# A change to a kernel

A Trainium2 kernel in raw Bass. Each change is traced through the code before it is run; then its result is given, and at the end why.

## The inputs

From the reference program:

~~~python
D_MODEL = 1024
BATCH = 1
SEQ = 512
DEPTH = 1
HEAD_DIM = 64
ATTN_HEADS = 8
ATTN_W = ATTN_HEADS * HEAD_DIM
CONV_W = 256
MEM_HEADS = 4
MEM_W = MEM_HEADS * HEAD_DIM
MIX_W = ATTN_W + CONV_W + MEM_W
N_MEM = 256
DILATED_PATTERNS = ((128, 1), (512, 4), (2048, 16))
ROPE_THETA = 500000.0
ROT_DIM = HEAD_DIM // 4
CONV_K = 31
FFN_CONV_K = 3
D_FF = 2816
IN_COLS = 3 * ATTN_W + 2 * CONV_W + MEM_W
SPLITS = (ATTN_W, 2 * ATTN_W, 3 * ATTN_W, 3 * ATTN_W + 2 * CONV_W)
NORM_EPS = 1e-6
NEG_INF = -1e30
DEPTH_2 = 2
FOX_HEADS = 8
NSA_HEADS = 8
NSA_KV_HEADS = 2
NSA_GROUP = NSA_HEADS // NSA_KV_HEADS
CMP_BLOCK = 32
CMP_STRIDE = 16
CMP_HIDDEN = 4 * HEAD_DIM
SEL_BLOCK = 64
SEL_TOPK = 16
WINDOW = 512
Q_BLOCK = 128
ROPE_DIM = HEAD_DIM // 4
D_FF_2 = 4 * D_MODEL
RMS_EPS = 1e-6
FORGET_BIAS_INIT = 3.0
FORCE_SCORE = 1e6
NEG_BIG = -1e30
FOX_W = FOX_HEADS * HEAD_DIM
NSA_W = NSA_HEADS * HEAD_DIM
KV_W = NSA_KV_HEADS * HEAD_DIM
D_IN = sum(SPLITS_2)
def setup_inputs(seed=0):
    out = dict(first_inputs(seed))
    for name, value in second_inputs(seed + 1).items():
        if name != "x":
            out[name + "_2"] = value
    return out
def setup_inputs(seed=0):
    import zlib
    import numpy as np
    out = dict(_drawn_inputs(seed))
    spreads = {}
    factors = {'mix_norm_g': 6.98,
     'mem_norm_g': 8.0,
     'q_norm_g': 8.0,
     'k_norm_g': 8.0,
     'mq_norm_g': 8.0,
     'mk_norm_g': 8.0,
     'conv_dw_b': 4.167,
     'conv_ln_g': 6.126,
     'conv_ln_b': 7.287,
     'ffn_norm_g': 3.717,
     'ffn_dw_b': 3.722,
     'norm_mix_2': 7.44,
     'b_forget_2': 5.378,
     'cmp_pos_2': 8.0,
     'cmp_b1_2': 8.0,
     'cmp_b2_2': 8.0,
     'norm_mlp_2': 3.831,
     'norm_final_2': 2.867}
    for name, (base, spread) in spreads.items():
        noise = np.random.default_rng([zlib.crc32(name.encode()), seed]).standard_normal(out[name].shape)
        drawn = base * np.exp(spread * noise) if base else spread * noise
        out[name] = __import__('jax').numpy.asarray(drawn.astype(out[name].dtype))
    for name, factor in factors.items():
        out[name] = (out[name] * factor).astype(out[name].dtype)
    return out
~~~

## The kernel

This version passes the check below. Parts that the changes do not touch are left out, as marked.

~~~python
import numpy as np
import concourse.bass as bass
from concourse import mybir
from contextlib import ExitStack
P = 128
S = 512
D = 1024
DC = D // P
HD = 64
NMEM = 256
CONV_K, CONV_W = 31, 256
HALO = CONV_K // 2
FF1, FF2 = 2816, 4096
LAYERS = 2
CMP_LEN, CMP_STEP = 32, 16
NCMP = (S - CMP_LEN) // CMP_STEP + 1
EPS = 1e-6
BIG = 1e30
TT = S // P
RING = 3
B_IN1, B_OUT1, B_UP1, B_DOWN1 = 0, 22, 30, 74
DOWN1_BLOCKS = 3
B_L = B_DOWN1 + DC * DOWN1_BLOCKS
IN1_ORDER = [("ga", 0), ("gg", 0), ("ga", 1), ("gg", 1), ("v", 0), ("q", 0), ("k", 0), ("v", 1), ("q", 1), ("k", 1),
             ("km", 0), ("q", 2), ("k", 2), ("km", 1), ("q", 3), ("k", 3), ("vm", 0), ("qm", 0), ("v", 2), ("qm", 1),
             ("vm", 1), ("v", 3)]
IN1_TAPS = {5: 5, 6: 3, 7: 3, 8: 6, 9: 3, 10: 3, 11: 5, 12: 3, 13: 3, 14: 5, 15: 3, 16: 3, 17: 6, 18: 5, 19: 6}
IN2, TURNS, GATES, BOTH, OUT2, UPDOWN = 0, 7, 31, 47, 55, 63
LAYER_BLOCKS = UPDOWN + 64
NBLOCKS = B_L + LAYERS * LAYER_BLOCKS
_PAR = [("mix_g", 8), ("mem_g", 8), ("q_g", 1), ("k_g", 1), ("mq_g", 1), ("mk_g", 1), ("inv_freq", 1),
# ... lines 32 to 41 left out
NPAR = _at
EARLY = PAR["ffn_g"][0]
def build(nc, xT, memT, positions, wstream, params, fconst, bconst, lncount, trig2, out):
    dt = mybir.dt
    f32, f32r, bf16 = dt.float32, dt.float32r, dt.bfloat16
    ALU, ACT, AX = mybir.AluOpType, mybir.ActivationFunctionType, mybir.AxisListType
    ctx = ExitStack()
    with ctx:
        KIB = 1024
        base = 16512
        def at(name, shape, dtype, offset):
            return nc.alloc_sbuf_tensor_at(name, [P, *shape], dtype, offset=base + offset)
        def sem(name):
            return ctx.enter_context(nc.semaphore(name))
# ... lines 56 to 61 left out
        R = 84 * KIB
        T = R + 88 * KIB
# ... lines 64 to 74 left out
        sqm = at("sqm", [2, NMEM], f32, R + 83 * KIB)
        accm = at("accm", [NMEM], f32, R + 85 * KIB)
        conv_acc = at("conv_acc", [2, S], f32, R + 47 * KIB)
        lnc = at("lnc", [TT, S], f32, R + 67 * KIB)
        srow = at("srow", [4, S], f32, R + 51 * KIB)
        vt1 = at("vt1", [2, S], f32, R + 75 * KIB)
        cos1 = at("cos1", [S], f32, R + 79 * KIB)
        sin1 = at("sin1", [S], f32, R + 81 * KIB)
        mem_x = at("mem_x", [DC, NMEM], f32, R)
        mn_hi = at("mn_hi", [DC, NMEM], f32r, R + 51 * KIB)
        mn_lo = at("mn_lo", [DC, NMEM], f32r, R + 59 * KIB)
        angle = at("angle", [3, 32], f32, R + 32 * KIB)
        pos_i = at("pos_i", [32], dt.int32, R + 33 * KIB)
        pos_f = at("pos_f", [32], f32, R + 34 * KIB)
        trig = at("trig", [2, 32], f32, R + 35 * KIB)
# ... lines 90 to 101 left out
        gates = at("gates", [TT, 24], f32, R + 50 * KIB + 512)
# ... lines 103 to 131 left out
        prow = at("prow", [4, S], f32, T)
# ... lines 133 to 135 left out
        Q = T + 16 * KIB
# ... lines 137 to 140 left out
        bc = at("bc", [2 * P + 4 * 248 + 8 * P], bf16, Q)
# ... lines 142 to 144 left out
        cols = at("cols", [4, 64], f32, Q + 32)
        cmpc = at("cmpc", [4, TT, 8], f32, Q + 32 + 1024)
# ... lines 147 to 155 left out
        def pcol(name, i=0, n=1):
            a = PAR[name][0] + i
            return par[:, a:a + n]
        ps = [ctx.enter_context(nc.psum_tensor(f"bank{i}", [P, S], f32)) for i in range(8)]
# ... lines 160 to 162 left out
        mem_loaded, par_loaded, mask_loaded, pos_loaded, lnc_loaded = (
            sem(n) for n in ("mem_loaded", "par_loaded", "mask_loaded", "pos_loaded", "lnc_loaded"))
        norm_sq, norm_sum, norm_rt, norm_hi, norm_lo = (
            sem(n) for n in ("norm_sq", "norm_sum", "norm_rt", "norm_hi", "norm_lo"))
        par_early, fc_loaded, norm_cols = sem("par_early"), sem("fc_loaded"), sem("norm_cols")
        norm_acc, norm_ri, norm_row = sem("norm_acc"), sem("norm_ri"), sem("norm_row")
# ... lines 169 to 176 left out
        trig_angle, trig_filled, trig_packed, trig_ready = (
            sem(n) for n in ("trig_angle", "trig_filled", "trig_packed", "trig_ready"))
        norm_gx = sem("norm_gx")
        scored, row_min, row_exp, p_scaled, p_turned, p_kept, pv_done = (
            sem(n) for n in ("scored", "row_min", "row_exp", "p_scaled", "p_turned", "p_kept",
                             "pv_done"))
        conv_taps, ln_sum, ln_centred, ln_sq, ln_rt, ln_full, ln_hi, ln_lo = (
            sem(n) for n in ("conv_taps", "ln_sum", "ln_centred", "ln_sq", "ln_rt", "ln_full", "ln_hi", "ln_lo"))
# ... lines 185 to 197 left out
        TAKER = {"q": "dve", "k": "dve", "qm": "act", "km": "act", "v": "act", "vm": "act", "ga": "dve",
# ... lines 199 to 201 left out
        def tile(kind, i, block, n, bank=None):
            who = TAKER[kind]
            taken[who] += 1
            tiles.append((kind, i, block, n, len(tiles) % 4 if bank is None else bank, who, taken[who]))
            return len(tiles) - 1
        IN1 = []
        for n, (kind, i) in enumerate(IN1_ORDER):
            IN1.append(tile(kind, i, B_IN1 + n, 1, n if n < 4 else (n - 4) % 3))
        QK = {t: e for e, t in enumerate(t for t in IN1 if tiles[t][0] in ("q", "k", "qm", "km"))}
        ROPE = {t: n for n, t in enumerate(t for t in IN1 if tiles[t][0] in ("q", "k"))}
        TURNED = {t: n for n, t in enumerate(t for t in IN1 if tiles[t][0] in ("v", "vm"))}
        def tokens(t):
            return NMEM if tiles[t][0] in ("km", "vm") else S
        OUT1 = [tile("add", m, B_OUT1 + m, 1) for m in range(DC)]
        UP1 = [tile(("fg", "fu")[i % 2], i // 2, B_UP1 + i, 1) for i in range(44)]
        DN1 = [tile("add", m, B_DOWN1 + DOWN1_BLOCKS * m, DOWN1_BLOCKS) for m in range(DC)]
# ... lines 218 to 220 left out
        V_SEQ = {4: 0, 5: 1, 0: 2, 1: 3, 2: 4, 3: 5}
        LIN = []
# ... lines 223 to 230 left out
            ph["gates"] = [tile("sig", n, o + GATES + n, 1, 3) for n in range(16)]
# ... lines 232 to 237 left out
                ph[f"down{half}"] = [tile("add", m, u + 16 + 2 * m, 2) for m in range(DC)]
            LIN.append(ph)
        def idx_of_rope(t):
            return tiles[t][1] + (4 if tiles[t][0] == "kr" else 0)
        def filled(t):
            return tiles[t][2] + tiles[t][3]
        def took(t):
            return (act_took if tiles[t][5] == "act" else dve_took), tiles[t][6]
        def first_sq(c):
            return sq[:, 0, :] if c == 0 else sq[:, 1, :] if c == DC - 1 else ps[6 + c % 2][:, :]
        NORM_AFTER = {2: OUT1, 3: DN1, 4: LIN[0]["out"], 5: LIN[0]["down1"], 6: LIN[1]["out"], 7: LIN[1]["down1"]}
        SCALED = {}
        for t in IN1[0:4] + UP1 + [t for ph in LIN for t in ph["in"] if tiles[t][0] in ("gate", "kz", "cmp", "v")]:
            SCALED[t] = len(SCALED) + 1
        NORM_G = {0: "mix_g", 1: "mem_g", 2: "ffn_g", 3: "norm_mix0", 4: "norm_mlp0", 5: "norm_mix1",
                  6: "norm_mlp1", 7: "norm_final"}
        T_ORDER = (0, 2, 1, 3)
        U1 = ([("b1", 2 * p + r, t) for p in range(4) for t in range(TT) for r in range(2)]
              + [("mem", 2 * p + r, t) for p in range(2) for t in range(TT) for r in range(2)])
        UF = [("fox", 2 * p + r, t) for p in range(4) for t in T_ORDER for r in range(2)]
        UN = [(k, p + 4 * r, t) for p in range(4) for t in T_ORDER for k in ("sel", "win") for r in range(2)]
        units, FIRST = list(U1), {"b1": 0}
# ... lines 260 to 264 left out
        NU = len(units)
        def width(u):
            kind, _, t = units[u][:3]
            return S if kind == "b1" else NMEM if kind == "mem" else P * (t + 1)
        LIN_OF = {FIRST["fox", l]: l for l in range(LAYERS)}
        GATED = ("sel", "win")
        def col_of(u):
            return (u + 16) % 64
        def s_bank(u):
            first = (2, 7, 0, 1) if units[u][3:] == (0,) else (0, 1, 2, 7)
            return ps[first[u % 4]]
        def output(u):
            kind, h, t = units[u][:3]
            cols_ = slice(t * P, (t + 1) * P)
            if kind in ("b1", "mem"):
                c = h // 2 + (6 if kind == "mem" else 0)
                return mix_hi[:, c, cols_], mix_lo[:, c, cols_]
            if kind == "fox":
                return ya_hi[:, h // 2, cols_], ya_lo[:, h // 2, cols_]
            return yn_hi[:, h % 4, cols_], yn_lo[:, h % 4, cols_]
        def outputs_before(u):
            return sum(1 for v in range(0, u, 2) if units[v][0] != "sel")
        RUNS = [(RING, B_L + TURNS), (B_L + TURNS + 24, B_L + LAYER_BLOCKS + TURNS),
# ... lines 288 to 290 left out
        def _(sp):
            sp.dma_start(w_raw[:, 0, :], wstream[0]).then_inc(w_loaded[0], 16)
            for n in range(4):
                sp.dma_start(x[:, 2 * n:2 * n + 2, :], xT[:, 2 * n:2 * n + 2, :]).then_inc(x_loaded[n], 16)
            for s in range(1, RING):
                sp.dma_start(w_raw[:, s, :], wstream[s]).then_inc(w_loaded[s], 16)
            sp.dma_start(mem_x[:, :, :], memT).then_inc(mem_loaded, 16)
            def load(slot, b, unsplit_before=False):
                if unsplit_before:
                    sp.wait_ge(blocks_done, b + (1 - RING))
                else:
                    sp.wait_ge(w_split, b + (1 - RING))
                sp.dma_start(w_raw[:, slot, :], wstream[b]).then_inc(w_loaded[slot], 16)
            for b0, b1 in RUNS:
                with sp.Fori(0, (b1 - b0) // RING) as turn:
                    for j in range(RING):
                        load((b0 + j) % RING, turn * RING + (b0 + j))
                for b in range(b0 + (b1 - b0) // RING * RING, b1):
# ... lines 309 to 315 left out
            def split(slot, loads, b, first=False):
                pool.wait_ge(w_loaded[slot], loads * 16)
                if not first:
                    pool.wait_ge(blocks_done, b + (1 - RING))
                nc.gpsimd.tensor_tensor(w_hi[:, slot, :], w_raw[:, slot, :], zeros,
                                        ALU.add).then_inc(w_rounded, 1)
                pool.wait_ge(w_rounded, b + 1)
                nc.gpsimd.tensor_tensor(w_lo[:, slot, :], w_raw[:, slot, :], w_hi[:, slot, :].bitcast(f32),
                                        ALU.subtract).then_inc(w_split, 1)
# ... lines 325 to 331 left out
            def split_run(b0, b1):
                with pool.Fori(0, (b1 - b0) // RING) as turn:
                    for j in range(RING):
                        split((b0 + j) % RING, turn + ((b0 + j) // RING + 1), turn * RING + (b0 + j))
                for b in range(b0 + (b1 - b0) // RING * RING, b1):
                    split(b % RING, b // RING + 1, b)
# ... lines 338 to 351 left out
        def _(pe):
# ... lines 353 to 404 left out
            def norm_spread(n, cols_=S):
                pe.wait_ge(norm_ri, max(n, 1))
                for t in range(cols_ // P):
                    col = ri[:, t:t + 1]
                    mm = nc.tensor.matmul(ps[7][:, t * P:(t + 1) * P], bass.AP(col.tensor, col.offset, [col.ap[0], [0, P]]),
                                          ident, start=True, stop=True)
                mm.then_inc(norm_row, 1)
            def norm(n):
                norm_mean(n)
                norm_spread(n)
            def linear_pair(ta, tb, ready, n=None):
                for c in range(DC):
                    linear(ta, hn_hi, hn_lo, S, DC, ready, part=(c, c + 1))
                    linear(tb, hn_hi, hn_lo, S, DC, part=(c, c + 1))
                    if n is not None and c == 3:
                        norm_mean(n)
                if n is not None:
                    norm_spread(n)
            def turn_tile(src, bank, n, rows=P):
                for t in range(n):
                    mm = nc.tensor.transpose(ps[bank][:, t * rows:(t + 1) * rows], src[0:rows, t * P:(t + 1) * P],
                                             ident[0:rows, 0:rows])
                return mm
            def rotate(n, src, cols_=S):
                if 0 < n <= len(ROPE):
                    pe.wait_ge(rope_sum, n)
                elif n:
                    pe.wait_ge(roped, n - len(ROPE))
                nc.tensor.matmul(ps[5][:, 0:cols_], rot, src, start=True, stop=True).then_inc(rotated, 1)
            def scores(i, u0, freed):
                kind, w = units[i][0], width(i)
                for u in (i, i + 1):
                    _, h, t = units[u][:3]
                    if u - u0 < 4:
                        pe.wait_ge(*freed[u - u0])
                    else:
                        pe.wait_ge(row_min if units[u - 4][0] == "b1" else row_exp, u - 3)
                    if kind == "fox":
                        nc.tensor.matmul(s_bank(u)[:, 0:w], headsel[0:96, h, :], c3[0:96, 0:w], start=True, stop=False)
# ... lines 444 to 459 left out
            def turn(j, u0):
                for u in (j, j + 1):
                    pe.wait_ge(p_scaled, u + 1)
                    if u - 2 >= u0:
                        pe.wait_ge(p_kept, u - 1)
                    for c in range(width(u) // P):
                        mm = nc.tensor.transpose(ps[4 + u % 2][:, c * P:(c + 1) * P],
                                                 prow[:, u % 4, c * P:(c + 1) * P], ident)
                    mm.then_inc(p_turned, 1)
# ... lines 469 to 496 left out
            def attend(u0, u1, freed, gates_from=None, gate_tiles=()):
                for i in range(u0, u1 + 6, 2):
                    gated_ = gates_from is not None and i >= gates_from
                    if gated_ and u0 <= i - 4 < u1:
                        turn(i - 4, u0)
                    if u0 < i < u1:
                        if units[i] == ("mem", 0, 0):
                            pe.wait_ge(qk_final, len(QK))
                        scores(i, u0, freed)
                    if not gated_ and u0 <= i - 4 < u1:
                        turn(i - 4, u0)
                    if i - 6 >= u0:
                        if i - 6 == gates_from:
                            pe.wait_ge(cmp_kept, 2 * (LIN_OF[u0] + 1))
                        values(i - 6)
                    if i < u1 and gated_:
                        for u in (i, i + 1):
                            t = units[u][2]
                            nc.tensor.matmul(s_bank(u)[:, t * P:width(u)], identb, causal, start=False,
                                             stop=True).then_inc(scored, 1)
                    for n in (i, i + 1):
                        if u0 == 0:
                            between1(n)
                        elif n < gates_from:
                            compressed(u0, n - u0)
                        elif n < u1:
                            c = 2 * (n - gates_from)
                            if c == 0:
                                pe.wait_ge(c_kept, TT * (LIN_OF[u0] + 1))
                            linear(gate_tiles[c // 8], hn_hi, hn_lo, S, DC, part=(c % 8, c % 8 + 2))
            def conv_mean():
                pe.wait_ge(conv_taps, 2 * CONV_K)
                for c in range(2):
                    mm = nc.tensor.matmul(ps[3][:, :], mean256, conv_acc[:, c, :], start=c == 0, stop=c == 1)
                mm.then_inc(ln_sum, 1)
            def conv_variance():
                pe.wait_ge(ln_sq, 2)
                for t in range(TT):
                    for c in range(2):
                        mm = nc.tensor.matmul(ps[3][:, t:t + 1], sqc[:, c, t * P:(t + 1) * P], mean256[:, 0:1],
                                              start=c == 0, stop=c == 1)
                mm.then_inc(ln_sum, 1)
            def between1(i):
                if i == 4:
                    pe.wait_ge(ln_ri, 1)
                    for t in range(TT):
                        col = lni[:, t:t + 1]
                        mm = nc.tensor.matmul(ps[3][:, t * P:(t + 1) * P],
                                              bass.AP(col.tensor, col.offset, [col.ap[0], [0, P]]), ident,
                                              start=True, stop=True)
                    mm.then_inc(ln_row, 1)
# ... lines 548 to 567 left out
            for i in range(len(IN1) + 2):
# ... lines 569 to 596 left out
                if 0 <= i - 1 < len(IN1):
# ... lines 598 to 610 left out
                    if t in TURNED:
                        pe.wait_ge(*took(t))
                        if TURNED[t]:
                            pe.wait_ge(v_kept, TURNED[t])
                        turn_tile(vt1[:, TURNED[t] % 2, :], 6, w // P).then_inc(v_turned, 1)
                if 0 <= i - 2 < len(IN1) and IN1[i - 2] in QK:
                    t = IN1[i - 2]
                    e = QK[t]
# ... lines 619 to 731 left out
        def _(act):
            A = nc.scalar.activation
            act.dma_start(par[:, 0:EARLY], params[:, 0:EARLY]).then_inc(par_early, 16)
            act.dma_start(fc[:, :], fconst).then_inc(fc_loaded, 16)
            def norm_first(n, src, hi):
                for c in range(DC):
                    if n == 0 and c % 2 == 0:
                        act.wait_ge(x_loaded[c // 2], 16)
                    if n == 0 and c == 0:
                        act.wait_ge(par_early, 16)
                    A(hi[:, c, :], src[:, c, :], ACT.Identity, scale=pcol(NORM_G[n], c)).then_inc(norm_hi, 1)
                    if n == 0 and c % 2 == 1:
                        if c > 1:
                            act.wait_ge(norm_lo, c - 1)
                        A(ps[5][:, :], src[:, c, :], ACT.Identity, scale=pcol(NORM_G[n], c)).then_inc(norm_gx, 1)
            def norm_first_squares(n, src):
                for c in range(DC):
                    if n == 0 and c >= 3:
                        act.wait_ge(norm_acc, c - 2)
                    elif n and c >= 2:
                        act.wait_ge(norm_acc, (DC - 2) * n + max(c - 2, 1))
                    A(first_sq(c) if n == 0 else sqm[:, c % 2, :], src[:, c, :], ACT.Square).then_inc(norm_sq, 1)
            def norm_first_root(n, cols_=S):
                act.wait_ge(norm_sum, n + 1)
                A(rt[:, 0:cols_ // P], ps[7][:, 0:cols_ // P], ACT.Sqrt, bias=pcol("eps")).then_inc(norm_rt, 1)
            def norm(n, src):
                for c in range(DC):
                    act.wait_ge(dve_took, tiles[NORM_AFTER[n][c]][6])
                    if c >= 2:
                        act.wait_ge(norm_acc, (DC - 2) * n + max(c - 2, 1))
                    else:
                        act.wait_ge(norm_sum, n)
                    A(sq[:, c % 2, :], src[:, c, :], ACT.Square).then_inc(norm_sq, 1)
                act.wait_ge(norm_sum, n + 1)
                A(rt[:, 0:TT], ps[7][:, 0:TT], ACT.Sqrt, bias=pcol("eps")).then_inc(norm_rt, 1)
            def norm_ahead(n, ts_):
                for c in range(DC):
                    act.wait_ge(dve_took, tiles[ts_[c]][6])
                    A(hn_hi[:, c, :], x[:, c, :], ACT.Identity, scale=pcol(NORM_G[n], c)).then_inc(norm_hi, 1)
                    if c >= 2:
                        act.wait_ge(norm_acc, (DC - 2) * n + max(c - 2, 1))
                    else:
                        act.wait_ge(norm_sum, n)
                    A(sq[:, c % 2, :], x[:, c, :], ACT.Square).then_inc(norm_sq, 1)
                act.wait_ge(norm_sum, n + 1)
                A(rt[:, 0:TT], ps[7][:, 0:TT], ACT.Sqrt, bias=pcol("eps")).then_inc(norm_rt, 1)
                act.wait_ge(norm_row, n)
                A(rs[:, :], ps[7][:, :], ACT.Copy).then_inc(rs_kept, 1)
            def exp_row(u):
                kind, w = units[u][0], width(u)
                act.wait_ge(row_min, u + 1)
                src = srow[:, u % 4, :] if kind == "b1" else s_bank(u)[:, 0:w]
                A(prow[:, u % 4, 0:w], src, ACT.Exp, scale=-1.0, bias=cols[:, 0, col_of(u):col_of(u) + 1],
                  accum_out=cols[:, 1, col_of(u):col_of(u) + 1]).then_inc(row_exp, 1)
            def keep_turned(u):
                act.wait_ge(p_turned, u + 1)
                A(pT[:, u % 4, 0:width(u)], ps[4 + u % 2][:, 0:width(u)], ACT.Copy).then_inc(p_kept, 1)
            def attend(u0, u1, gates_from=None, gate_tiles=()):
                for i in range(u0, u1 + 4, 2):
                    for n in (i, i + 1):
                        if gates_from is not None and n < gates_from:
                            compressed(u0, n - u0)
                        g = -1 if gates_from is None else (n - gates_from) // 4 - 1
                        if 0 <= g < len(gate_tiles) and (n - gates_from) % 4 == 0:
                            act.wait_ge(*took(gate_tiles[g]))
                            A(sg[:, g, :], sg[:, g, :], ACT.Tanh, scale=0.5).then_inc(gated, 1)
                    for r in range(2):
                        if i - 4 >= u0:
                            keep_turned(i - 4 + r)
                        if 0 < i < u1:
                            exp_row(i + r)
            def compressed(u0, n):
                t, step = n // 8, n % 8
                done = TT * LIN_OF[u0] + t
                if step == 3:
                    act.wait_ge(c_shift, done + 1)
                    if t:
                        act.wait_ge(c_turned, done)
                    A(cprob[:, :, 0:NCMP], crow[:, 0:8 * NCMP].rearrange("p (h n) -> p h n", h=8), ACT.Exp,
                      scale=-1.0).then_inc(c_exp, 1)
                if step == 5:
                    act.wait_ge(c_turned, done + 1)
                    A(cprobT[:, t, :], ps[3][:, 0:256], ACT.Copy).then_inc(c_kept, 1)
            norm_first(0, x, hn_hi)
            act.dma_start(pos_i[:, :], positions).then_inc(pos_loaded, 16)
            act.dma_start(par[:, EARLY:], params[:, EARLY:]).then_inc(par_loaded, 16)
            norm_first_squares(0, x)
            act.wait_ge(mem_loaded, 16)
            norm_first(1, mem_x, mn_hi)
            norm_first_root(0)
            act.wait_ge(norm_row, 1)
            A(rs[:, :], ps[7][:, :], ACT.Copy).then_inc(rs_kept, 1)
            act.dma_start(lnc[:, :, :], lncount).then_inc(lnc_loaded, 16)
            act.dma_start(bc[:, :], bconst).then_inc(mask_loaded, 16)
            for i in range(len(IN1) + 1):
                if i == len(IN1) - 1:
                    for c in range(2):
                        act.wait_ge(ln_centred, c + 1)
                        A(sqc[:, c, :], conv_acc[:, c, :], ACT.Square).then_inc(ln_sq, 1)
                    act.wait_ge(ln_sum, 2)
                    A(lnr[:, :], ps[3][:, 0:TT], ACT.Sqrt, bias=pcol("eps")).then_inc(ln_rt, 1)
                if i == len(IN1):
                    for u in range(2):
                        exp_row(u)
                if i == 2:
                    norm_first_squares(1, mem_x)
                    act.wait_ge(trig_angle, 1)
                    A(trig[:, :, :], angle[:, 0:2, :], ACT.Sin).then_inc(trig_packed, 1)
                    act.wait_ge(trig_packed, 1)
                    act.wait_ge(trig_filled, 2)
                    for n, full in enumerate((sin1, cos1)):
                        for row in (0, 8, 64, 72):
                            act.dma_start(full[row:row + 8, :].rearrange("f (a j) -> f a j", a=16),
                                          trig[:, n, :]).then_inc(trig_ready, 16)
                if i == 6:
                    norm_first_root(1, NMEM)
                if i < len(IN1):
# ... lines 849 to 1004 left out
        def _(dve):
            V = nc.vector
            chain = [0]
            def link(ins):
                chain[0] += 1
                ins.then_inc(dve_chain, 1)
                dve.wait_ge(dve_chain, chain[0])
            def norm_add(n, c, cols_=S):
                dve.wait_ge(norm_sq, DC * n + c + 1)
                if c > 1:
                    dve.wait_ge(norm_acc, (DC - 2) * n + c - 1)
                run, q_ = (accm, sqm) if n == 1 else (acc, sq)
                V.tensor_tensor(run[:, 0:cols_], q_[:, 0, 0:cols_] if c == 1 else run[:, 0:cols_],
                                first_sq(c) if n == 0 else q_[:, c % 2, 0:cols_], ALU.add).then_inc(norm_acc, 1)
            def norm_inverse(n, cols_=S):
                dve.wait_ge(norm_rt, n + 1)
                V.reciprocal(ri[:, 0:cols_ // P], rt[:, 0:cols_ // P]).then_inc(norm_ri, 1)
            def scale(t):
                dve.wait_ge(blocks_done, filled(t))
                bank = ps[tiles[t][4]]
                V.tensor_tensor(bank[:, :], bank[:, :], rs[:, :], ALU.mult).then_inc(rs_applied, 1)
            def norm(n, src):
                norm_inverse(n)
                dve.wait_ge(norm_row, n)
                for c in range(DC):
                    V.scalar_tensor_tensor(out=yout[:, c, :], in0=src[:, c, :], scalar=pcol(NORM_G[n], c), in1=ps[7][:, :],
                                           op0=ALU.mult, op1=ALU.mult).then_inc(out_full, 1)
            def norm_low(n, src, hi, lo):
                for c in range(DC):
                    dve.wait_ge(norm_hi, DC * n + c + 1)
                    V.scalar_tensor_tensor(out=lo[:, c, :], in0=src[:, c, :], scalar=pcol(NORM_G[n], c),
                                           in1=hi[:, c, :].bitcast(f32), op0=ALU.mult, op1=ALU.subtract).then_inc(norm_lo, 1)
            def norm_columns(n, cols_=S):
                a, b = (0, TT) if n == 0 else (TT, TT + cols_ // P)
                dve.wait_ge(norm_rt, n + 1)
                V.tensor_scalar(cols[:, 3, a:b], ps[7][:, 0:b - a], EPS, EPS, ALU.add, ALU.mult)
                V.reciprocal(cols[:, 2, a:b], rt[:, 0:b - a]).then_inc(norm_cols, 1)
            taps = [0]
            def conv_tap():
# ... lines 1044 to 1061 left out
            def between1(i):
                if i == 6:
                    dve.wait_ge(ln_row, 1)
                    for c in range(2):
                        V.scalar_tensor_tensor(out=lny[:, c, :], in0=conv_acc[:, c, :], scalar=pcol("ln_g", c),
                                               in1=ps[3][:, :], op0=ALU.mult, op1=ALU.mult).then_inc(ln_full, 1)
            def compressed(u0, n):
# ... lines 1069 to 1078 left out
                if step == 3:
# ... lines 1080 to 1082 left out
                    if t == 0:
                        vb = bass.AP(valid0.tensor, valid0.offset, [valid0.ap[0], [0, 8], [1, NCMP]])
                        link(V.tensor_tensor(pr, pr, vb, ALU.mult))
                    link(V.reciprocal(cmpc[:, 2, t, :], cmpc[:, 1, t, :]))
                    link(V.tensor_tensor(cmpc[:, 3, t, :], cmpc[:, 2, t, :], gates[:, t, 0:22:3], ALU.mult))
                    w_ = cmpc[:, 3, t, :]
                    wb = bass.AP(w_.tensor, w_.offset, [w_.ap[0], [1, 8], [0, NCMP]])
                    V.tensor_tensor(pr, pr, wb, ALU.mult).then_inc(c_prob, 1)
            def minima(i):
                for u in (i, i + 1):
                    kind, h, t = units[u][:3]
                    w, mn = width(u), cols[:, 0, col_of(u):col_of(u) + 1]
                    dve.wait_ge(scored, u + 1)
                    if kind == "b1":
                        V.tensor_tensor_reduce(out=srow[:, u % 4, :], in0=s_bank(u)[:, :], in1=lnc[:, t, :], scale=1.0,
                                               scalar=3e38, op0=ALU.add, op1=ALU.min, accum_out=mn).then_inc(row_min, 1)
                    else:
                        V.tensor_reduce(mn, s_bank(u)[:, 0:w], AX.X, ALU.min).then_inc(row_min, 1)
            def scale_rows(j):
                kind, h, t = units[j][:3]
                k = col_of(j)
                r, f = cols[:, 2, k:k + 2], cols[:, 3, k:k + 2]
                dve.wait_ge(row_exp, j + 2)
                link(V.reciprocal(r, cols[:, 1, k:k + 2]))
                if kind in GATED:
                    a_ = 3 * h + (1 if kind == "sel" else 2)
                    link(V.tensor_tensor(f, r, gates[:, t, a_:a_ + 13:12], ALU.mult))
                    r = f
                for u in (j, j + 1):
                    V.tensor_scalar(prow[:, u % 4, 0:width(u)], prow[:, u % 4, 0:width(u)], r[:, u - j:u - j + 1], None,
                                    ALU.mult).then_inc(p_scaled, 1)
            def attend(u0, u1, gates_from=None, gate_tiles=()):
                for i in range(u0, u1 + 6, 2):
                    gated_ = gates_from is not None and i >= gates_from
                    g = (i - gates_from) // 4 - 1 if gated_ else -1
                    if 0 <= g < len(gate_tiles) and (i - gates_from) % 4 == 0:
                        if g == 0:
                            dve.wait_ge(scored, gates_from)
                        if g == 12:
                            dve.wait_ge(pv_done, outputs_before(gates_from))
                        dve.wait_ge(blocks_done, filled(gate_tiles[g]))
                        V.tensor_tensor(sg[:, g, :], ps[3][:, :], rs[:, :], ALU.mult).then_inc(dve_took, 1)
                    if gated_ and u0 <= i - 2 < u1:
                        scale_rows(i - 2)
                    if u0 < i < u1:
                        minima(i)
                    if not gated_ and u0 <= i - 2 < u1:
                        scale_rows(i - 2)
                    for n in (i, i + 1):
                        if u0 == 0:
                            between1(n)
                        elif n < gates_from:
                            compressed(u0, n - u0)
                    j = i - 6
                    if j >= u0 and units[j][0] != "sel":
                        dve.wait_ge(pv_done, outputs_before(j) + 1)
                        hi, lo = output(j)
                        V.tensor_copy(hi, ps[6][:, 0:P]).then_inc(o_hi, 1)
                        dve.wait_ge(o_hi, outputs_before(j) + 1)
                        V.tensor_tensor(lo, ps[6][:, 0:P], hi.bitcast(f32), ALU.subtract).then_inc(o_lo, 1)
# ... lines 1143 to 1174 left out
            TWO_PI = 2 * np.pi
# ... lines 1176 to 1178 left out
            MAGIC = 12582912.0
            PI = 3.1415925
            ang, turns, red = (angle[:, i, :] for i in range(3))
            link(V.tensor_copy(pos_f[:, :], pos_i[:, :]))
            link(V.tensor_scalar(ang, pos_f[:, :], pcol("inv_freq"), None, ALU.mult))
            link(V.tensor_scalar(turns, ang, 1.0 / TWO_PI, MAGIC, ALU.mult, ALU.add))
            link(V.tensor_scalar(turns, turns, -MAGIC, None, ALU.add))
            for c_ in (C1, C2, C3):
                link(V.scalar_tensor_tensor(out=ang, in0=turns, scalar=-c_, in1=ang, op0=ALU.mult, op1=ALU.add))
            norm_columns(0)
            norm_inverse(0)
            link(V.tensor_scalar(turns, ang, np.pi / 2, None, ALU.add))
            link(V.tensor_scalar(red, turns, PI, -TWO_PI, ALU.is_gt, ALU.mult))
            link(V.tensor_tensor(turns, turns, red, ALU.add))
            link(V.tensor_scalar(turns, turns, PI, -PI, ALU.min, ALU.max))
            V.tensor_scalar(ang, ang, PI, -PI, ALU.min, ALU.max).then_inc(trig_angle, 1)
            V.memset(conv_in[:, :, 0:HALO], 0.0)
            V.memset(conv_in[:, :, HALO + S:], 0.0)
            dve.wait_ge(mem_loaded, 16)
            norm_low(1, mem_x, mn_hi, mn_lo)
            dve.wait_ge(rs_kept, 1)
            for i in range(len(IN1) + 2):
                if i == 2:
                    for c in range(1, DC - 1):
                        norm_add(1, c, NMEM)
                if i == 6:
                    dve.wait_ge(trig_ready, 128)
                if i == 6:
                    norm_columns(1, NMEM)
                if i == 20:
                    dve.wait_ge(ln_sum, 1)
                    for c in range(2):
                        V.tensor_tensor(conv_acc[:, c, :], conv_acc[:, c, :], ps[3][:, :], ALU.subtract).then_inc(ln_centred, 1)
                if i == 22:
                    dve.wait_ge(ln_rt, 1)
                    V.reciprocal(lni[:, :], lnr[:, :]).then_inc(ln_ri, 1)
                    minima(0)
                if i < len(IN1) and tiles[IN1[i]][0] == "gg":
                    c = tiles[IN1[i]][1]
                    scale(IN1[i - 1])
                    scale(IN1[i])
                    dve.wait_ge(*took(IN1[i]))
                    dve.wait_ge(rs_applied, SCALED[IN1[i]])
                    V.tensor_tensor(conv_in[:, c, HALO:HALO + S], ps[tiles[IN1[i - 1]][4]][:, :], tmp[:, 2, :],
                                    ALU.mult).then_inc(dve_took, 1)
# ... lines 1224 to 1308 left out
            for l in range(LAYERS):
# ... lines 1310 to 1320 left out
                for i in range(len(jobs) + 2):
# ... lines 1322 to 1351 left out
                    if i == 3:
# ... lines 1353 to 1358 left out
                        V.scalar_tensor_tensor(out=za[:, :, 0:8], in0=z[:, :, 0:8], scalar=-1.0, in1=z[:, :, 0:8],
                                               op0=ALU.mult, op1=ALU.max).then_inc(fg_abs, 1)
                        link(V.tensor_scalar(mz, z[:, :, 0:8], 0.0, None, ALU.min))
                        dve.wait_ge(fg_exp, l + 1)
                        link(V.tensor_scalar(gates[:, :, :], ze[:, :, 8:32], 1.0, None, ALU.add))
                        link(V.reciprocal(gates[:, :, :], gates[:, :, :]))
                        e8 = ze[:, :, 0:8]
                        link(V.tensor_scalar(w_, e8, 2.0, None, ALU.add))
                        link(V.reciprocal(w_, w_))
# ... lines 1368 to 1452 left out
def _blocks(w, chunks=8):
    k, m = w.shape
    kc_, mt_ = k // P, m // P
    w = w.reshape(kc_, P, mt_, P).transpose(2, 1, 0, 3)
    pad = -kc_ % 8
    if pad:
        w = np.concatenate([w, np.zeros((mt_, P, pad, P), w.dtype)], axis=2)
    return w.reshape(mt_, P, (kc_ + pad) // 8, 1024).transpose(0, 2, 1, 3).reshape(-1, P, 1024)
# ... lines 1461 to 1466 left out
    for kind, n in IN1_ORDER:
# ... lines 1468 to 1498 left out
    def put(name, a):
        at, w = PAR[name]
        par[:a.shape[0], at:at + w] = a
    def chunks(v):
        return v.reshape(-1, P).T
# ... lines 1504 to 1534 left out
def _inv_freq():
    f = np.float32
    return np.power(f(500000.0), -np.arange(0, 16, 2, dtype=f) / f(16)).astype(f)
# ... lines 1538 to 1556 left out
    sel = np.zeros((P, 8, P), f)
# ... lines 1558 to 1560 left out
    bconst = np.concatenate([np.eye(P, dtype=f), causal, cmask, sel.reshape(P, -1)], axis=1).astype(np.dtype("bfloat16"))
# ... lines 1562 to 1564 left out
    lnc = np.where(count > 0, -np.log(np.maximum(count, 1)), BIG).astype(f)
    lnc = lnc.reshape(TT, P, S).transpose(1, 0, 2)
# ... lines 1567 to 1572 left out
def kernel(**inputs):
# ... lines 1574 to 1576 left out
    fconst, bconst, lnc, trig2 = _constants()
    arrays = {
        "xT": np.ascontiguousarray(i["x"][0].T.reshape(DC, P, S).transpose(1, 0, 2)),
        "memT": np.ascontiguousarray(i["mem"][0].T.reshape(DC, P, NMEM).transpose(1, 0, 2)),
        "positions": np.tile(i["positions"].reshape(16, 32), (8, 1)),
# ... lines 1582 to 1585 left out
    aps = [nc.dram_tensor(n, a.shape, mybir.dt.from_np(a.dtype), kind="ExternalInput").ap() for n, a in arrays.items()]
    out = nc.dram_tensor("out", (P, DC, S), mybir.dt.float32, kind="ExternalOutput").ap()
# ... lines 1588 to 1591 left out
~~~

## The check

Each version is built for the chip and then run in the instruction-level simulator with its race detector on. The run must end, and the outputs must be finite and agree with the reference within bounds. A version can fail by a data race, a semaphore race, a deadlock, NaN or inf, wrong values, a read of memory that it has not written, or a refusal by the build. The simulator fills memory that was never written with NaN and refuses most reads of bytes that still belong to an earlier tile. The race detector takes semaphore waits and drains, with what follows from them, as order. Queue order serves between TensorE's matmuls and transposes, except in the row-tile case below; on another engine it does not order a compute instruction's write after an earlier compute instruction's read, whatever the distance. It also counts as data races, when nothing orders them, two engines on one PSUM bank and 32-partition quadrant, reads included; two matmuls from different row tiles of one tiling mode into one bank and quadrant; and two Pool instructions in which different Q7 cores both read or both write the same 16 partitions, the cores being counted from each operand's start partition. A wait on an engine's compute instruction covers its earlier compute instructions. Most reads of SBUF or PSUM bytes last written under another tensor's name are refused, padding included.

## Change 1, to the kernel above

~~~diff
--- before.py
+++ after.py
@@ -18,13 +18,14 @@
 BIG = 1e30
 TT = S // P
 RING = 3
+SINES_AT = 7
 B_IN1, B_OUT1, B_UP1, B_DOWN1 = 0, 22, 30, 74
 DOWN1_BLOCKS = 3
 B_L = B_DOWN1 + DC * DOWN1_BLOCKS
 IN1_ORDER = [("ga", 0), ("gg", 0), ("ga", 1), ("gg", 1), ("v", 0), ("q", 0), ("k", 0), ("v", 1), ("q", 1), ("k", 1),
              ("km", 0), ("q", 2), ("k", 2), ("km", 1), ("q", 3), ("k", 3), ("vm", 0), ("qm", 0), ("v", 2), ("qm", 1),
              ("vm", 1), ("v", 3)]
-IN1_TAPS = {5: 5, 6: 3, 7: 3, 8: 6, 9: 3, 10: 3, 11: 5, 12: 3, 13: 3, 14: 5, 15: 3, 16: 3, 17: 6, 18: 5, 19: 6}
+IN1_TAPS = {3: 3, 4: 4, 5: 5, 6: 3, 7: 3, 8: 6, 9: 3, 10: 3, 11: 6, 12: 3, 13: 3, 14: 6, 15: 3, 16: 3, 17: 5, 18: 3}
 IN2, TURNS, GATES, BOTH, OUT2, UPDOWN = 0, 7, 31, 47, 55, 63
 LAYER_BLOCKS = UPDOWN + 64
 NBLOCKS = B_L + LAYERS * LAYER_BLOCKS
@@ -245,6 +246,8 @@
             return (act_took if tiles[t][5] == "act" else dve_took), tiles[t][6]
         def first_sq(c):
             return sq[:, 0, :] if c == 0 else sq[:, 1, :] if c == DC - 1 else ps[6 + c % 2][:, :]
+        def mem_sq(c):
+            return sqm[:, c % 2, :] if c in (0, DC - 1) else ps[6][:, (c % 2) * NMEM:(c % 2 + 1) * NMEM]
         NORM_AFTER = {2: OUT1, 3: DN1, 4: LIN[0]["out"], 5: LIN[0]["down1"], 6: LIN[1]["out"], 7: LIN[1]["down1"]}
         SCALED = {}
         for t in IN1[0:4] + UP1 + [t for ph in LIN for t in ph["in"] if tiles[t][0] in ("gate", "kz", "cmp", "v")]:
@@ -273,6 +276,10 @@
         def s_bank(u):
             first = (2, 7, 0, 1) if units[u][3:] == (0,) else (0, 1, 2, 7)
             return ps[first[u % 4]]
+        def in_place(u):
+            return units[u][0] in GATED
+        def exponentials(u):
+            return s_bank(u)[:, 0:width(u)] if in_place(u) else prow[:, u % 4, 0:width(u)]
         def output(u):
             kind, h, t = units[u][:3]
             cols_ = slice(t * P, (t + 1) * P)
@@ -301,7 +308,16 @@
                 else:
                     sp.wait_ge(w_split, b + (1 - RING))
                 sp.dma_start(w_raw[:, slot, :], wstream[b]).then_inc(w_loaded[slot], 16)
+            for b in range(RING, SINES_AT):
+                load(b % RING, b)
+            sp.wait_ge(trig_packed, 1)
+            sp.wait_ge(trig_filled, 2)
+            for n, full in enumerate((sin1, cos1)):
+                for row in (0, 8, 64, 72):
+                    sp.dma_start(full[row:row + 8, :].rearrange("f (a j) -> f a j", a=16),
+                                 trig[:, n, :]).then_inc(trig_ready, 16)
             for b0, b1 in RUNS:
+                b0 = max(b0, SINES_AT)
                 with sp.Fori(0, (b1 - b0) // RING) as turn:
                     for j in range(RING):
                         load((b0 + j) % RING, turn * RING + (b0 + j))
@@ -437,6 +453,8 @@
                     _, h, t = units[u][:3]
                     if u - u0 < 4:
                         pe.wait_ge(*freed[u - u0])
+                    elif in_place(u - 4):
+                        pe.wait_ge(p_scaled, u - 3)
                     else:
                         pe.wait_ge(row_min if units[u - 4][0] == "b1" else row_exp, u - 3)
                     if kind == "fox":
@@ -612,6 +630,8 @@
                         pe.wait_ge(*took(t))
                         if TURNED[t]:
                             pe.wait_ge(v_kept, TURNED[t])
+                        else:
+                            pe.wait_ge(norm_acc, 2 * (DC - 2))
                         turn_tile(vt1[:, TURNED[t] % 2, :], 6, w // P).then_inc(v_turned, 1)
                 if 0 <= i - 2 < len(IN1) and IN1[i - 2] in QK:
                     t = IN1[i - 2]
@@ -750,7 +770,7 @@
                         act.wait_ge(norm_acc, c - 2)
                     elif n and c >= 2:
                         act.wait_ge(norm_acc, (DC - 2) * n + max(c - 2, 1))
-                    A(first_sq(c) if n == 0 else sqm[:, c % 2, :], src[:, c, :], ACT.Square).then_inc(norm_sq, 1)
+                    A(first_sq(c) if n == 0 else mem_sq(c), src[:, c, :], ACT.Square).then_inc(norm_sq, 1)
             def norm_first_root(n, cols_=S):
                 act.wait_ge(norm_sum, n + 1)
                 A(rt[:, 0:cols_ // P], ps[7][:, 0:cols_ // P], ACT.Sqrt, bias=pcol("eps")).then_inc(norm_rt, 1)
@@ -781,7 +801,7 @@
                 kind, w = units[u][0], width(u)
                 act.wait_ge(row_min, u + 1)
                 src = srow[:, u % 4, :] if kind == "b1" else s_bank(u)[:, 0:w]
-                A(prow[:, u % 4, 0:w], src, ACT.Exp, scale=-1.0, bias=cols[:, 0, col_of(u):col_of(u) + 1],
+                A(exponentials(u), src, ACT.Exp, scale=-1.0, bias=cols[:, 0, col_of(u):col_of(u) + 1],
                   accum_out=cols[:, 1, col_of(u):col_of(u) + 1]).then_inc(row_exp, 1)
             def keep_turned(u):
                 act.wait_ge(p_turned, u + 1)
@@ -821,8 +841,8 @@
             norm_first_root(0)
             act.wait_ge(norm_row, 1)
             A(rs[:, :], ps[7][:, :], ACT.Copy).then_inc(rs_kept, 1)
-            act.dma_start(lnc[:, :, :], lncount).then_inc(lnc_loaded, 16)
-            act.dma_start(bc[:, :], bconst).then_inc(mask_loaded, 16)
+            act.wait_ge(trig_angle, 1)
+            A(trig[:, :, :], angle[:, 0:2, :], ACT.Sin).then_inc(trig_packed, 1)
             for i in range(len(IN1) + 1):
                 if i == len(IN1) - 1:
                     for c in range(2):
@@ -830,19 +850,14 @@
                         A(sqc[:, c, :], conv_acc[:, c, :], ACT.Square).then_inc(ln_sq, 1)
                     act.wait_ge(ln_sum, 2)
                     A(lnr[:, :], ps[3][:, 0:TT], ACT.Sqrt, bias=pcol("eps")).then_inc(ln_rt, 1)
+                    exp_row(0)
                 if i == len(IN1):
-                    for u in range(2):
-                        exp_row(u)
-                if i == 2:
+                    exp_row(1)
+                if i == 4:
                     norm_first_squares(1, mem_x)
-                    act.wait_ge(trig_angle, 1)
-                    A(trig[:, :, :], angle[:, 0:2, :], ACT.Sin).then_inc(trig_packed, 1)
-                    act.wait_ge(trig_packed, 1)
-                    act.wait_ge(trig_filled, 2)
-                    for n, full in enumerate((sin1, cos1)):
-                        for row in (0, 8, 64, 72):
-                            act.dma_start(full[row:row + 8, :].rearrange("f (a j) -> f a j", a=16),
-                                          trig[:, n, :]).then_inc(trig_ready, 16)
+                if i == 8:
+                    act.dma_start(lnc[:, :, :], lncount).then_inc(lnc_loaded, 16)
+                    act.dma_start(bc[:, :], bconst).then_inc(mask_loaded, 16)
                 if i == 6:
                     norm_first_root(1, NMEM)
                 if i < len(IN1):
@@ -1015,7 +1030,8 @@
                     dve.wait_ge(norm_acc, (DC - 2) * n + c - 1)
                 run, q_ = (accm, sqm) if n == 1 else (acc, sq)
                 V.tensor_tensor(run[:, 0:cols_], q_[:, 0, 0:cols_] if c == 1 else run[:, 0:cols_],
-                                first_sq(c) if n == 0 else q_[:, c % 2, 0:cols_], ALU.add).then_inc(norm_acc, 1)
+                                first_sq(c) if n == 0 else mem_sq(c) if n == 1 else q_[:, c % 2, 0:cols_],
+                                ALU.add).then_inc(norm_acc, 1)
             def norm_inverse(n, cols_=S):
                 dve.wait_ge(norm_rt, n + 1)
                 V.reciprocal(ri[:, 0:cols_ // P], rt[:, 0:cols_ // P]).then_inc(norm_ri, 1)
@@ -1029,8 +1045,8 @@
                 for c in range(DC):
                     V.scalar_tensor_tensor(out=yout[:, c, :], in0=src[:, c, :], scalar=pcol(NORM_G[n], c), in1=ps[7][:, :],
                                            op0=ALU.mult, op1=ALU.mult).then_inc(out_full, 1)
-            def norm_low(n, src, hi, lo):
-                for c in range(DC):
+            def norm_low(n, src, hi, lo, chunks):
+                for c in chunks:
                     dve.wait_ge(norm_hi, DC * n + c + 1)
                     V.scalar_tensor_tensor(out=lo[:, c, :], in0=src[:, c, :], scalar=pcol(NORM_G[n], c),
                                            in1=hi[:, c, :].bitcast(f32), op0=ALU.mult, op1=ALU.subtract).then_inc(norm_lo, 1)
@@ -1103,13 +1119,15 @@
                 k = col_of(j)
                 r, f = cols[:, 2, k:k + 2], cols[:, 3, k:k + 2]
                 dve.wait_ge(row_exp, j + 2)
+                if kind in GATED:
+                    r = ps[6][:, 256 + k:256 + k + 2]
                 link(V.reciprocal(r, cols[:, 1, k:k + 2]))
                 if kind in GATED:
                     a_ = 3 * h + (1 if kind == "sel" else 2)
                     link(V.tensor_tensor(f, r, gates[:, t, a_:a_ + 13:12], ALU.mult))
                     r = f
                 for u in (j, j + 1):
-                    V.tensor_scalar(prow[:, u % 4, 0:width(u)], prow[:, u % 4, 0:width(u)], r[:, u - j:u - j + 1], None,
+                    V.tensor_scalar(prow[:, u % 4, 0:width(u)], exponentials(u), r[:, u - j:u - j + 1], None,
                                     ALU.mult).then_inc(p_scaled, 1)
             def attend(u0, u1, gates_from=None, gate_tiles=()):
                 for i in range(u0, u1 + 6, 2):
@@ -1183,10 +1201,10 @@
             link(V.tensor_scalar(ang, pos_f[:, :], pcol("inv_freq"), None, ALU.mult))
             link(V.tensor_scalar(turns, ang, 1.0 / TWO_PI, MAGIC, ALU.mult, ALU.add))
             link(V.tensor_scalar(turns, turns, -MAGIC, None, ALU.add))
+            norm_columns(0)
+            norm_inverse(0)
             for c_ in (C1, C2, C3):
                 link(V.scalar_tensor_tensor(out=ang, in0=turns, scalar=-c_, in1=ang, op0=ALU.mult, op1=ALU.add))
-            norm_columns(0)
-            norm_inverse(0)
             link(V.tensor_scalar(turns, ang, np.pi / 2, None, ALU.add))
             link(V.tensor_scalar(red, turns, PI, -TWO_PI, ALU.is_gt, ALU.mult))
             link(V.tensor_tensor(turns, turns, red, ALU.add))
@@ -1194,11 +1212,9 @@
             V.tensor_scalar(ang, ang, PI, -PI, ALU.min, ALU.max).then_inc(trig_angle, 1)
             V.memset(conv_in[:, :, 0:HALO], 0.0)
             V.memset(conv_in[:, :, HALO + S:], 0.0)
-            dve.wait_ge(mem_loaded, 16)
-            norm_low(1, mem_x, mn_hi, mn_lo)
             dve.wait_ge(rs_kept, 1)
             for i in range(len(IN1) + 2):
-                if i == 2:
+                if i == 4:
                     for c in range(1, DC - 1):
                         norm_add(1, c, NMEM)
                 if i == 6:
@@ -1209,14 +1225,17 @@
                     dve.wait_ge(ln_sum, 1)
                     for c in range(2):
                         V.tensor_tensor(conv_acc[:, c, :], conv_acc[:, c, :], ps[3][:, :], ALU.subtract).then_inc(ln_centred, 1)
+                if i == 21:
+                    minima(0)
                 if i == 22:
                     dve.wait_ge(ln_rt, 1)
                     V.reciprocal(lni[:, :], lnr[:, :]).then_inc(ln_ri, 1)
-                    minima(0)
                 if i < len(IN1) and tiles[IN1[i]][0] == "gg":
                     c = tiles[IN1[i]][1]
                     scale(IN1[i - 1])
                     scale(IN1[i])
+                    dve.wait_ge(mem_loaded, 16)
+                    norm_low(1, mem_x, mn_hi, mn_lo, range(4 * c, 4 * c + 4))
                     dve.wait_ge(*took(IN1[i]))
                     dve.wait_ge(rs_applied, SCALED[IN1[i]])
                     V.tensor_tensor(conv_in[:, c, HALO:HALO + S], ps[tiles[IN1[i - 1]][4]][:, :], tmp[:, 2, :],
~~~

### Trace

1. The diff in order.
- `SINES_AT = 7`, and `IN1_TAPS` is redistributed from tile 3.
- `mem_sq(c)`: memory-norm squares for c=1..6 move from `sqm` to halves of `ps[6]`.
- `in_place`, `exponentials`: for "sel"/"win" units the exponentials stay in `s_bank(u)`.
- SP loads blocks 3..6, waits `trig_packed` and `trig_filled`, issues the eight sine DMAs, then starts its first run at 7.
- PE `scores` waits `p_scaled` when `in_place(u - 4)`. The first v turn waits `norm_acc` 12.
- ACT: squares, Sin, `exp_row` and the lnc and bc DMAs move.
- DVE: `norm_add` reads `mem_sq`, `norm_low` is split in halves, `norm_columns(0)` and `norm_inverse(0)` come earlier, and `minima(0)` moves to i=21.
- `scale_rows`: for gated kinds `r = ps[6][:, 256 + k:256 + k + 2]`.

2. Tap counts. The old sum is 5+3+3+6+3+3+5+3+3+5+3+3+6+5+6 = 62. The new sum is 3+4+5+3+3+6+3+3+6+3+3+6+3+3+5+3 = 62. `conv_mean` waits `2 * CONV_K` = 62, so the total holds. The last taps are now at 18, ahead of the `ln_sum` wait at i=20. The body of `conv_tap` is left out.

3. SP loop. B_L = 74 + 24 = 98, so the first run was (3, 105). With b0=7, (105-7)//3 = 32 turns cover 7..102, and the remainder is 103 and 104. The slot `(7+j)%3` equals the slot of the absolute block, since each turn adds 3. The explicit loads of 3..6 wait `w_split` 1..4, which Pool reaches after PE completes blocks 1..4. Later runs begin above 7, so `max` leaves them alone. No block is skipped or repeated.

4. Can SP's wait on `trig_packed` hang? Sin on ACT waits `trig_angle`, which DVE raises before its `rs_kept` wait. Before it, DVE waits `norm_rt` 1, which comes from ACT's `norm_first_root(0)`, ahead of Sin. ACT's `norm_row` 1 needs only `norm_ri` from `norm_inverse(0)`, now earlier in the DVE queue. None of this needs block 7. The `trig_filled` producer is not printed but is not changed. Each DMA adds 16, and 8 × 16 = 128 matches `dve.wait_ge(trig_ready, 128)`. Closed on the printed lines.

5. Memory squares in bank 6. `ps[6]` held `first_sq` for c=2, 4 and 6 of norm 0; DVE consumed those by `norm_acc` 6, before `rs_kept`. ACT at i=4 writes c=0 to `sqm[0]`, c=1 to the upper half of bank 6, c=2 to the lower. For c=2 ACT waits `norm_acc` 6+max(0,1)=7, that is after add c=1. For c=3 it waits 7 again, already met, and writes the upper half, which add 1 has read. But DVE's add c=2 reads the lower half of the same bank. Does that collide? Add 2 waits `norm_sq` 8+3=11, so it may begin once square c=2 completes, while square c=3 needs only `norm_acc` 7. ACT's write of square 3 and DVE's read of square 2 share bank 6 and all quadrants with nothing between them.

6. Check of that count against `norm_first_squares`: `act.wait_ge(norm_acc, (DC - 2) * n + max(c - 2, 1))` gives c=2→7, c=3→7, c=4→8, c=5→9. Add c increments `norm_acc` to 6+c. So square 3 is gated by add 1 only, square 4 by add 2, square 5 by add 3. Thus square 4 (ACT write, lower half) can overlap add 3 (DVE read, upper half) as well. The old operands were SBUF buffers `sqm[:, c % 2, :]`, where disjoint bytes sufficed. The Trainium skill's PSUM page states that ScalarE and VectorE on one bank and quadrant at once collide even at disjoint columns. Here that is a bank conflict in the checker's terms. The wait `dve.wait_ge(norm_sq, DC * n + c + 1)` orders the square before its own add only.

7. Bank 6 afterwards: the first v transpose writes `ps[6]`, and the new `pe.wait_ge(norm_acc, 12)` follows add c=6. This closes the handover to PE; the conflict of step 6 lies inside the norm.

8. `norm_low` halves. i=1 takes chunks 0..3, i=3 takes 4..7, both after `norm_hi` 8+c+1, which ACT raises before its loop. `mem_x` is still read by the squares at i=4. The writers that later reuse its bytes are partly left out.

9. `exp_row(0)` at ACT i=21 waits `row_min` 1 from `minima(0)` at DVE i=21, which waits `scored` 1 and 2. With `units[0][3:]` empty the banks are 0 and 1; tile 21 sits in bank (21-4)%3 = 2. No printed line makes those scores wait on tile 21. PE's issue position is left out, so nothing further is drawn.

10. In-place exponentials. ACT writes `s_bank(u)`, DVE reads it after `row_exp`, and the next scores in that bank wait `p_scaled, u - 3`, which is the scaling of unit u-4. The operands are fp32 in PSUM, legal for both engines. The score banks close.

11. Reciprocals in bank 6. The columns are 256..319, disjoint from `ps[6][:, 0:P]`, but in the bank where `values` accumulates, as the output read shows. At gated PE step i the order is `turn(i-4)`, `scores(i)`, `values(i-6)`, then the masked matmul raising `scored`. The first two require scaling only up to pair i-4. DVE's `scale_rows(i - 2)` requires `row_exp(i)`, hence `scored` from the end of PE step i-2, which covers `values(i-8)`. Is `values(i-6)` before or after it? Both hang on `keep_turned(i-5)`. The `output(i-8)` wait on `pv_done` reaches no later than `values(i-8)`. No printed line orders them; the waits inside `values` are left out. A DVE write of all four quadrants beside PE writes of bank 6 is a second conflict.

12. Weighing. No index, count or hang fault emerged. The conflict of steps 5 and 6, ACT squares against DVE adds in bank 6, is met first and rests on printed waits alone. Step 11 repeats the kind of fault in the gated attention. The forecast is a data race on a PSUM bank.

Verdict before the run: it fails with a data race (chance of passing: 5 in 100).

### Result

The version failed with a data race.

~~~text
PsumBankConflict: PSUM bank conflict (core 0): DVE READ(bank6) and the earlier Activation WRITE(bank6) both use PSUM bank 6, partitions 0-31, and nothing orders them: the earlier instruction is Activation instruction #41 and engine DVE is only synchronized with Activation instructions through #40.
Prior Instruction I-13073 : ACT Activation wait:S[norm_acc]>=7 out=[dt.float32@bank6_set+256:[[512, 128], [1, 256]]] in=[dt.float32@mem_x_74_set+768:[[2048, 128], [1, 256]], 0, 1, 0] func=ActivationFunctionType.Square  update:S[norm_sq]++1
Current Instruction I-15415 : DVE TensorTensor wait:S[norm_acc]>=7 out=[dt.float32@accm_67_set:[[256, 128], [1, 256]]] in=[dt.float32@accm_67_set:[[256, 128], [1, 256]], dt.float32@bank6_set:[[512, 128], [1, 256]]] op=AluOpType.add  update:S[norm_acc]++1
~~~

## Trying a fix

Steps 5 and 6 found this: the Activation `Square` at `bank6_set+256` is c=3, gated only by `norm_acc` 7, while the DVE add reads c=2 at `bank6_set`. DVE is synchronized only through Activation #40, and the write is #41. Neighbouring squares need separate banks. Step 11's gated reciprocals likely repeat the fault and return to `cols`.

~~~diff
--- before.py
+++ after.py
@@ -248,5 +248,5 @@
             return sq[:, 0, :] if c == 0 else sq[:, 1, :] if c == DC - 1 else ps[6 + c % 2][:, :]
         def mem_sq(c):
-            return sqm[:, c % 2, :] if c in (0, DC - 1) else ps[6][:, (c % 2) * NMEM:(c % 2 + 1) * NMEM]
+            return sqm[:, c % 2, :] if c in (0, DC - 1) else ps[6 + c % 2][:, 0:NMEM]
         NORM_AFTER = {2: OUT1, 3: DN1, 4: LIN[0]["out"], 5: LIN[0]["down1"], 6: LIN[1]["out"], 7: LIN[1]["down1"]}
         SCALED = {}
@@ -855,4 +855,5 @@
                     exp_row(1)
                 if i == 4:
+                    act.wait_ge(rs_kept, 1)
                     norm_first_squares(1, mem_x)
                 if i == 8:
@@ -1120,6 +1121,4 @@
                 r, f = cols[:, 2, k:k + 2], cols[:, 3, k:k + 2]
                 dve.wait_ge(row_exp, j + 2)
-                if kind in GATED:
-                    r = ps[6][:, 256 + k:256 + k + 2]
                 link(V.reciprocal(r, cols[:, 1, k:k + 2]))
                 if kind in GATED:
~~~

Of squares 1 to 6, even ones use bank 6 and odd ones bank 7. Square c waits for add c-2, the last reader of its bank, so add c-1 reads the other bank. Waiting `rs_kept` orders the copy out of bank 7 before square 1. Add 5 is bank 7's last read before the norm sum can use it. The left-out `norm_mean`, tap code and attention waits may still hide a race or hang, notably around the earlier `minima(0)`. Chance of passing: 62 in 100.

The patched version passed the check.

The run passes, so the bank conflict is cured in the simulator; the patched version was not run on a chip. "Square c waits for add c-2" holds only from c=3 on: squares 0 and 1 wait for no add of this norm, and square 2 waits for add 1. The `rs_kept` wait and the return to `cols` were not tested alone. The latter guesses at the left-out waits of `values` and gives up the gated reciprocals in bank 6. The in-place exponentials and the early sine loads remain.

## Why change 1 failed

The deciding rule is the checker's: two engines on one PSUM bank and 32-partition quadrant need an order between them, reads included. The Trainium skill's PSUM page agrees: VectorE and ScalarE on one bank and quadrant raise `PSUM_COLLISION` even at disjoint columns, so a chip would be harmed whenever the two overlap. Before the change the squares lay in `sqm` in SBUF, where disjoint bytes suffice.

The trace in hindsight. The forecast was right. Step 5 decided it, naming the exact pair; step 6 recounted the waits correctly.

One step is false, harmlessly. Step 3 says Pool reaches `w_split` 1..4 "after PE completes blocks 1..4". `w_split` n ends block n-1, whose wait is `blocks_done` ≥ n-3, so only n=4 needs PE, and it needs one block.

Step 11's second conflict was never shown by a run, and it rested on the left-out `values`. The patched version takes the reciprocals out of bank 6, so its pass does not tell whether that conflict was real. Its run settles the doubts of steps 2, 4, 8 and 9, for the simulator only.

To carry over. When a double buffer between two engines moves from SBUF into PSUM, put its two halves in different banks or different 32-partition quadrants, or recount the waits so that the write of one half never overlaps the read of the other.
